# A change to a kernel

A Trainium2 kernel in raw Bass. Each change is traced through the code before it is run; then its result is given, and at the end why.

## The inputs

From the reference program:

~~~python
D_MODEL = 1024
BATCH = 1
SEQ = 256
DEPTH = 1
CHUNK = 64
MEM_LEN = 256
FOX_HEADS = 8
FOX_HEAD_DIM = 64
FOX_WIDTH = FOX_HEADS * FOX_HEAD_DIM
POOL_WIDTH = D_MODEL - FOX_WIDTH
POOL_WINDOWS = (2, 4, 8, 16)
POOL_GROUPS = len(POOL_WINDOWS)
POOL_GROUP_DIM = POOL_WIDTH // POOL_GROUPS
IN_COLS = 3 * FOX_WIDTH + POOL_WIDTH + FOX_HEADS
MEM_HEADS = 4
MEM_HEAD_DIM = 128
MEM_WIDTH = MEM_HEADS * MEM_HEAD_DIM
D_FF = ((-(-8 * D_MODEL // 3) + 255) // 256) * 256
Q_BLOCK = 128
EPS = 1e-6
DEPTH_2 = 2
N_A_LAYERS = DEPTH_2 // 2
N_B_LAYERS = DEPTH_2 - N_A_LAYERS
HEAD_DIM = 64
N_HEADS = D_MODEL // (2 * HEAD_DIM)
D_FF_2 = 2816
CONV_WIDTH = 3
NORM_EPS = 1e-6
_drawn_inputs = setup_inputs
def setup_inputs(seed=0):
    out = dict(first_inputs(seed))
    for name, value in second_inputs(seed + 1).items():
        if name != "x":
            out[name + "_2"] = value
    return out
def setup_inputs(seed=0):
    import zlib
    import numpy as np
    out = dict(_drawn_inputs(seed))
    spreads = {}
    factors = {'g_q_fox': 3.135,
     'g_k_fox': 3.151,
     'g_mem_q': 6.713,
     'g_mem_kv': 4.337,
     'g_q_mem': 6.553,
     'g_k_mem': 6.325,
     'g_ffn': 5.26,
     'kv_norm_g_2': 28.392,
     'attn_subln_g_2': 39.512,
     'norm_g_2': 6.601,
     'attn_lambda_2': 8.0}
    for name, (base, spread) in spreads.items():
        noise = np.random.default_rng([zlib.crc32(name.encode()), seed]).standard_normal(out[name].shape)
        drawn = base * np.exp(spread * noise) if base else spread * noise
        out[name] = __import__('jax').numpy.asarray(drawn.astype(out[name].dtype))
    for name, factor in factors.items():
        out[name] = (out[name] * factor).astype(out[name].dtype)
    return out
~~~

## The kernel

This version passes the check below. Parts that the changes do not touch are left out, as marked.

~~~python
import math
from contextlib import ExitStack
import numpy as np
import concourse.bass as bass
from concourse import mybir
F32 = mybir.dt.float32
F32R = mybir.dt.float32r
ALU = mybir.AluOpType
ACT = mybir.ActivationFunctionType
AX = mybir.AxisListType
P = 128
S = 256
TOKS = S // P
D = 1024
KD = D // P
HALF = 512
# ... lines 17 to 24 left out
RING = 3
UNIT = 2048
U_IN, U_MK, U_OUT, U_MV0, U_MQ, U_MV1, U_MO = 0, 8, 10, 14, 15, 17, 18
# ... lines 28 to 60 left out
def build(nc, a, out):
# ... lines 62 to 65 left out
    with ctx:
        def sb(name, shape, dt=F32):
            return ctx.enter_context(nc.sbuf_tensor(name, shape, dt))
        def sem(name):
            return ctx.enter_context(nc.semaphore(name))
        raw = [sb(f"w_raw{s}", [P, UNIT]) for s in range(RING)]
# ... lines 72 to 77 left out
        Z = sb("Z", [P, TOKS, 4 * HALF])
# ... lines 79 to 91 left out
        work = sb("work", [P, 4096])
        junk = sb("junk", [P, HALF])
        tmp = sb("tmp", [P, TOKS, HALF])
# ... lines 95 to 129 left out
        scores = [work[:, 384 * i:384 * i + 384] for i in range(4)]
        probs = [work[:, 1536 + 384 * i:1920 + 384 * i] for i in range(4)]
        pT = [work[:, 3072 + 512 * i:3584 + 512 * i] for i in range(2)]
        gate = work[:, 0:512].rearrange("p (t c) -> p t c", t=2)
        actn = work[:, 512:1024].rearrange("p (t c) -> p t c", t=2)
        uT = work[:, 1024:1024 + 4 * (S + 2)].rearrange("p (k t) -> p k t", k=4)
        convx = QT
        qz_g = [QT[:, :, :].rearrange("p (c m) t -> p m c t", m=2),
                Z[:, :, 0:D].rearrange("p m (c t) -> p m c t", c=4)]
        mprobs = [work[:, 512 * i:512 * i + 512] for i in range(4)]
        PAD = 8
        pool_rows = Z[:, :, 0:2 * (PAD + S)].rearrange("p t (g c) -> p t g c", g=2)
        poolT = [pool_rows[:, g // 2, g % 2, :] for g in range(4)]
        kt_hi = KT[:, 4:8, :].rearrange("p c t -> p (c t)")
        win = [kt_hi[:, (PAD + S) * i:(PAD + S) * (i + 1)] for i in range(2)]
        win16 = [Z[:, i, 2 * (PAD + S):3 * (PAD + S)] for i in range(2)]
        wmean = kt_hi[:, 2 * (PAD + S):2 * (PAD + S) + S]
        mixT = gpost[:, :].rearrange("p (g t) -> p g t", g=4)
        osq = Z[:, :, 2 * HALF:3 * HALF]
        conv_places = [Z[:, :, 0:512], Z[:, :, 512:1024], Z[:, :, 1024:1536], Z[:, :, 1536:2048],
                       nat[:, :, 0:512], nat[:, :, 512:1024]]
        k_nat = [Z[:, :, 0:512], Z[:, :, 512:1024]]
        q_nat = [Z[:, :, 1024:1536], Z[:, :, 1536:2048]]
        B = [ctx.enter_context(nc.psum_tensor(f"B{i}", [P, HALF], F32)) for i in range(6)]
        T = [ctx.enter_context(nc.psum_tensor(f"T{i}", [P, HALF], F32)) for i in range(2)]
        PAIR = [(B[0], B[1]), (B[2], B[3]), (B[4], B[5])]
        TURN = [T[0], T[1], B[4], B[5]]
        TURN_LATE = [T[0], T[1], B[2], B[3]]
        TURN_MEM = [T[1], B[5], B[4], B[2]]
        def turn_banks(name):
            return {"ffn0": TURN_MEM, "ffn4": TURN_LATE}.get(name, TURN)
        GU = PAIR[2]
        FILL = PAIR[1]
        OUTP = (PAIR[0], PAIR[1])
        MQB, MVB = PAIR[0], PAIR[1]
        MO0, MO1 = (B[2], B[3]), (B[0], B[1])
        MOP = ((MO0[0], MO1[0]), (MO0[1], MO1[1]))
        F0 = (B[3], B[0])
        AO = (PAIR[0], PAIR[2])
# ... lines 169 to 174 stand in the diff
        in_id, in_small, in_const = sem("ident_in"), sem("small_in"), sem("const_in")
        in_gain, in_xgain = sem("gain_rows_in"), sem("mix_gain_row_in")
        gain_T, gain_ok = sem("gains_turned"), sem("gains_ready")
        post_in = sem("post_gain_in")
        mem_t, mem_hi, mem_lo = sem("mem_chunks_turned"), sem("mem_T_hi_written"), sem("mem_T_lo_written")
        mo_t, mo_hi, mo_lo = sem("mem_out_turned"), sem("mem_out_T_hi_written"), sem("mem_out_T_lo_written")
        mix_t, mix_hi, mix_lo = sem("fox_out_turned"), sem("fox_T_hi_written"), sem("fox_T_lo_written")
        pool_hi, pool_lo = sem("pool_T_hi_written"), sem("pool_T_lo_written")
        fill_tok0 = sem("fill_group_tok0_done")
        mv_tok0 = sem("memory_values_tile0_done")
        t_done, xt_hi, xt_lo = sem("chunk_turned"), sem("xt_hi_written"), sem("xt_lo_written")
        ssq, rstd = sem("row_squares_summed"), sem("row_rstd_ready")
        h_up = sem("h_part_updated")
        tok0_done = sem("sum_tok0_half_done")
        mq_tok0 = sem("memory_queries_tok0_done")
        ev_a, ev_d = sem("group_evacuated_tok0"), sem("group_evacuated_tok1")
        hn_sq, hn_sum, hn_r, hn_x = sem("head_squared"), sem("head_summed"), sem("head_rstd"), sem("head_normed")
        ht, ht_a, ht_d = sem("heads_turned"), sem("heads_T_bank0_out"), sem("heads_T_bank1_out")
        wf_hi_s, wf_lo_s = sem("wf_hi_written"), sem("wf_lo_written")
        f_done, f_raw, f_out = sem("f_product"), sem("f_product_out"), sem("f_logit_out")
        f_act, f_log = sem("f_exp_ln"), sem("f_log_ready")
        c_done, c_out, c_hi = sem("cumsum_done"), sem("cumsum_out"), sem("cumsum_hi_written")
        logf_0, sel_ok = sem("log_f_zeroed"), sem("selectors_ready")
        pt_done, pt_out = sem("pool_turned"), sem("pool_T_out")
        mixed_ok, py_done = sem("pool_mixed"), sem("pool_product")
        mixed16_ok, pads16_ok = sem("widest_window_mixed"), sem("widest_window_pads_zero")
        at_s, at_x, at_e, at_r, at_c, at_v = (sem("scores_done"), sem("row_max_ready"),
                                                    sem("exp_done"), sem("probs_turned"), sem("probs_T_out"),
                                                    sem("values_done"))
        at_o, at_a = sem("attention_out"), sem("diff_probs_ready")
        pads_ok = sem("pool_pads_zero")
        eps_l = sem("eps_sum2_ready")
        kv_t, kv_hi, kv_lo = sem("kv_chunks_turned"), sem("kv_T_hi_written"), sem("kv_T_lo_written")
        q_t, q_hi, q_lo = sem("q_chunks_turned"), sem("q_T_hi_written"), sem("q_T_lo_written")
        ao_t, ao_hi, ao_lo = sem("head_pair_turned"), sem("head_pair_T_hi_written"), sem("head_pair_T_lo_written")
        qz_ok = sem("query_halves_zeroed")
# ... lines 211 to 222 left out
        EV_IN, EV_MEMKV, EV_CIN, EV_K, EV_Q0, EV_V0, EV_Q1, EV_V1 = 0, 4, 6, 12, 14, 15, 16, 17
        EV_P = EV_IN + 3
        SLOTS = ((2, 3), (3, 2), (1, 1), (2, 1), (1, 1), (2, 1), (1, 1), (1, 3))
        HN_D = 5
        FILL_Q, FILL_V = ((3, 3), (3, 4)), ((2, 3), (3, 3), (2, 1), (2, 0))
        @block.sync
        def _(sp):
            def load(u, slot, parts):
                if not (isinstance(u, int) and u < RING):
                    sp.wait_ge(*((w0_lo, 4 * u - 8) if isinstance(u, int) and u < RING + 2 else (w_lo, u - RING - 1)))
                for dst, src in parts:
                    sp.dma_start(dst, src).then_inc(w_loaded[slot], 16)
            def k_unit(u, w, k0, col):
                v = w.rearrange("(k p) f -> p k f", p=P)
                r = raw[u % RING][:, :].rearrange("p (k c) -> p k c", k=4)
                load(u, u % RING, [(r[:, i:i + 2, :], v[:, k0 + i:k0 + i + 2, col:col + HALF]) for i in (0, 2)])
            def ffn(u0, w_gu, w_dn):
                gu = w_gu.rearrange("(k p) f -> p k f", p=P)
                def up(j, u, slot, k0):
                    r = raw[slot][:, :].rearrange("p (k c) -> p k c", k=4)
                    load(u, slot, [(r[:, :, 0:256], gu[:, k0:k0 + 4, bass.ds(j * 256, 256)]),
                                   (r[:, :, 256:512], gu[:, k0:k0 + 4, bass.ds(j * 256 + FF, 256)])])
                def down(j, u, slot):
                    rows = w_dn[bass.ds(j * 256, 256), :].rearrange("(k p) f -> p k f", p=P)
                    load(u, slot, [(raw[slot][:, D * k:D * k + D], rows[:, k, :]) for k in range(2)])
                up(0, u0, u0 % RING, 0)
                up(0, u0 + 1, (u0 + 1) % RING, 4)
                def step(i):
                    up(i + 1, u0 + 2 + 3 * i, (u0 + 2) % RING, 0)
                    up(i + 1, u0 + 3 + 3 * i, (u0 + 3) % RING, 4)
                    down(i, u0 + 4 + 3 * i, (u0 + 4) % RING)
                with sp.Fori(0, FJ - 2) as i:
                    step(i)
                step(FJ - 2)
                down(FJ - 1, u0 + 32, (u0 + 32) % RING)
            def k_groups(u0, w, cols):
                for g, col in enumerate(cols):
# ... lines 260 to 270 stand in the diff
            k_groups(U_MK, a["w_mem_kv"][0], (0,))
            for n, (k0, col) in enumerate(((4, 0), (4, 512), (0, 0), (0, 512))):
                k_unit(U_OUT + n, a["w_out"][0], k0, col)
            k_unit(U_MV0, a["w_mem_kv"][0], 0, 512)
            k_groups(U_MQ, a["w_mem_q"][0], (0,))
            k_unit(U_MV1, a["w_mem_kv"][0], 4, 512)
            k_unit(U_MO, a["w_mem_out"][0], 0, 0)
            k_unit(U_MO + 1, a["w_mem_out"][0], 0, 512)
            ffn(U_FFN[0], a["w_gate_up"][0], a["w_down"][0])
            ffn(U_FFN[1], a["ffn_w_gu_2"][0, 0], a["ffn_w_down_2"][0, 0])
            k_groups(U_CIN, a["conv_w_in_2"][0], (0, 1024, 2048, 1536, 2560, 512))
            k_groups(U_COUT, a["conv_w_out_2"][0], (0, 512))
            ffn(U_FFN[2], a["ffn_w_gu_2"][0, 1], a["ffn_w_down_2"][0, 1])
            ffn(U_FFN[3], a["ffn_w_gu_2"][1, 0], a["ffn_w_down_2"][1, 0])
            k_groups(U_K, a["w_kv_2"], (0, 512))
            k_groups(U_Q0, a["attn_w_q_2"][0], (0,))
            k_groups(U_V0, a["w_kv_2"], (1024,))
            k_groups(U_Q1, a["attn_w_q_2"][0], (512,))
            k_groups(U_V1, a["w_kv_2"], (1536,))
            for n, (k0, col) in enumerate(((0, 0), (0, 512), (4, 0), (4, 512))):
                k_unit(U_O + n, a["attn_w_o_2"][0], k0, col)
            ffn(U_FFN[4], a["ffn_w_gu_2"][1, 1], a["ffn_w_down_2"][1, 1])
            for t in range(TOKS):
                for half in range(2):
                    sp.wait_ge(h_up, h_ready("out", t, half))
                    sp.dma_start(out[0, t * P:t * P + P, half * HALF:half * HALF + HALF],
                                 h[:, t, half * HALF:half * HALF + HALF]).then_inc(out_done, 16)
            sp.wait_ge(out_done, 64)
        @block.gpsimd
        def _(pool):
            steps = [0]
            def link(ins):
                steps[0] += 1
                ins.then_inc(pool_step, 1)
                pool.wait_ge(pool_step, steps[0])
            for o, n in ((G_MEMKV, "g_mem_kv"), (G_MEMQ, "g_mem_q"), (G_FFN, "g_ffn")):
                pool.dma_start(grow2[o - G_ROWS1:o - G_ROWS1 + 8, :],
# ... lines 308 to 323 left out
            with nc.allow_non_contiguous_dma(reason="8 columns of w_in"):
                pool.dma_start(wf[:, :, :], a["w_in"][0].rearrange("(k p) f -> p k f", p=P)[:, :, 2048:2056])\
# ... lines 326 to 429 left out
        def _(act):
            act.dma_start(ident[:, :], a["c_ident"]).then_inc(in_id, 16)
            act.dma_start(grow2[0:8, :], a["g_mix"][0].rearrange("(k c) -> k c", c=P)).then_inc(in_xgain, 16)
            def split(u, slot, n, to=None):
# ... lines 434 to 438 left out
                act.activation(whi[slot if to is None else to][:, :], raw[slot][:, :], ACT.Copy).then_inc(w_hi, 1)
# ... lines 440 to 443 left out
            def turned_hi(name, gain_cols, t, k0=0, k1=KD):
                for k in range(k0, min(k1, CHUNKS[name])):
# ... lines 446 to 448 left out
                    act.activation(xhi[:, k, t * P:t * P + P], turn_banks(name)[k // 2][:, (k % 2) * P:(k % 2) * P + P], ACT.Copy,
                                   scale=gains[:, g:g + 1]).then_inc(xt_hi, 1)
            def tok_squares(stat, src, t, waits):
                for half in range(2):
# ... lines 453 to 456 left out
                    act.activation(junk[:, :], src(t, half), ACT.Square, scale=math.sqrt(MEAN[stat] / D),
                                   accum_out=SS[:, ST[stat], t, half:half + 1]).then_inc(ssq, 1)
            def h_squares(stat, reader, t):
                waits = [(in_x[t], 16)] * 2 if reader == "x" else [(h_up, h_ready(reader, t, half)) for half in range(2)]
                tok_squares(stat, lambda t, half: h[:, t, half * HALF:half * HALF + HALF], t, waits)
# ... lines 462 to 474 left out
            def evac(e, u_last, dst, pair, stat):
                act.wait_ge(w_used, u_last + 1)
                act.wait_ge(rstd, 2 * ST[stat] + 1)
                act.activation(dst, pair[0][:, :], ACT.Copy, scale=RS[:, ST[stat], 0:1]).then_inc(ev_a, 1)
# ... lines 479 to 484 left out
            def heads_out(n, dst, gain_col=None, scale=1.0, bank=T[0]):
                act.wait_ge(ht, 2 * n + 1)
                g = scale if gain_col is None else gains[:, gain_col:gain_col + 1]
                act.activation(dst, bank[:, :].rearrange("p (c t) -> p c t", c=2), ACT.Copy, scale=g)\
                    .then_inc(ht_a, 1)
            def mem_round_hi(r):
                t, k0 = r // 2, 4 * (r % 2)
                act.wait_ge(mem_t, r + 1)
                for j in range(4):
                    g = G_MEMKV + k0 + j
                    act.activation(yhi[:, k0 + j, t * P:t * P + P], T[1][:, j * P:j * P + P], ACT.Copy,
                                   scale=gains[:, g:g + 1]).then_inc(mem_hi, 1)
            def mem_squares(t):
                tok_squares("mem", lambda t, half: nat[:, t, half * HALF:half * HALF + HALF], t, [(in_mem[t], 16)] * 2)
            def fill_evac(g, dst, stat):
                act.wait_ge(fill_tok0, g + 1)
                act.wait_ge(rstd, 2 * ST[stat] + 1)
                act.activation(dst, FILL[0][:, :], ACT.Copy, scale=RS[:, ST[stat], 0:1]).then_inc(ev_a, 1)
            def fox_queries_out():
                act.wait_ge(ht, 2 * HT_QF + 1)
                act.wait_ge(qz_ok, 2)
                for m in range(2):
                    r = slice(m * FOX_DH, m * FOX_DH + FOX_DH)
                    ins = act.activation(qz_g[0][r, m, 0:2, :], T[0][r, :].rearrange("p (c t) -> p c t", c=2), ACT.Copy,
                                         scale=gains[r, G_QF:G_QF + 1])
                ins.then_inc(ht_a, 1)
            def probs_out(r0, i, cols, bank=None):
                act.wait_ge(at_r, r0 + i + 1)
                if i >= 2:
                    act.wait_ge(at_v, r0 + i - 1)
                src = T[i % 2] if bank is None else bank
                act.activation(pT[i % 2][:, 0:cols], src[:, 0:cols], ACT.Copy).then_inc(at_c, 1)
            def causal_exp(x0, i, src, sign=1.0):
                act.wait_ge(at_x, x0 + 2 * i + 2)
                for t, c0, c1 in ((0, 0, 128), (1, 128, 384)):
                    col = 2 * i + t
                    act.activation(probs[i % 4][:, c0:c1], src[:, c0:c1], ACT.Exp,
                                   bias=nmax[:, col:col + 1], scale=sign, accum_out=lsum[:, col:col + 1]).then_inc(at_e, 1)
            def fox_exp(i):
# ... lines 524 to 529 stand in the diff
                    turned_hi("x", lambda k: G_MIX + k, 0, k, k + 2)
                    act.wait_ge(in_w0[k // 2], 16)
                c = slice(k % 4 * HALF, k % 4 * HALF + HALF)
                act.activation(whi[k // 4][:, c], raw[k // 4][:, c], ACT.Copy).then_inc(w0_hi, 1)
            h_squares("h0", "x", 0)
            turned_hi("x", lambda k: G_MIX + k, 1)
            split_at(2)
            h_squares("h0", "x", 1)
            for t in range(TOKS):
                act.dma_start(nat[:, t, :], a["mem"][0, t * P:t * P + P, :]).then_inc(in_mem[t], 16)
            act.wait_ge(in_small, 64)
            act.activation(wfhi[:, :, :], wf[:, :, :], ACT.Copy).then_inc(wf_hi_s, 1)
            split_at(3)
            evac(EV_IN, 1, Z[:, 0, 0:512], PAIR[0], "h0")
            act.wait_ge(sel_ok, 2)
            head_square(0, Z[:, :, 0:512], EV_IN)
            act.wait_ge(f_done, 1)
            act.activation(fT[:, :], T[0][0:FOX_H, 0:S], ACT.Copy).then_inc(f_raw, 1)
            split_at(4, 5)
            act.wait_ge(f_out, 3)
            act.activation(fl[:, 2, :], fl[:, 1, :], ACT.Exp, scale=-1.0).then_inc(f_act, 1)
            act.wait_ge(lam_ok, 2)
            act.activation(lam4[:, 2:4], lam4[:, 0:2], ACT.Exp).then_inc(lam_ok, 1)
            act.wait_ge(f_act, 1)
            act.activation(fl[:, 3, :], fl[:, 2, :], ACT.Ln, bias=1.0).then_inc(f_act, 1)
            evac(EV_IN + 1, 3, Z[:, 0, 512:1024], PAIR[1], "h0")
            act.wait_ge(gain_ok, 6)
            fox_queries_out()
            head_square(1, Z[:, :, 512:1024], EV_IN + 1)
            split_at(6)
            mem_round_hi(0)
            split_at(7)
            act.wait_ge(c_done, 1)
            act.activation(cT[0:CK, :], B[3][0:CK, 0:S], ACT.Copy).then_inc(c_hi, 1)
            evac(EV_IN + 2, 5, Z[:, 0, 1536:2048], PAIR[2], "h0")
            heads_out(HT_KF, KT[:, 0:2, :], G_KF)
            split_at(8)
            fox_exp(0)
            for i in range(FOX_H):
# ... lines 569 to 578 left out
                elif i == 2:
                    act.wait_ge(pt_done, 1)
                    act.activation(pool_rows[:, 0, :, PAD:PAD + S], T[1][:, :].rearrange("p (c t) -> p c t", c=2), ACT.Copy)\
# ... lines 582 to 588 left out
                elif i == 6:
                    act.wait_ge(py_done, 1)
                    act.wait_ge(w_used, U_IN + 8)
                    for g in range(4):
                        act.activation(xhi[:, 4 + g, :], B[g // 2][:, g % 2 * S:g % 2 * S + S], ACT.Copy,
                                       scale=gains[:, G_POOL + g:G_POOL + g + 1]).then_inc(pool_hi, 1)
            fill_evac(1, nat[:, 0, HALF:D], "mem")
            split_at(12)
            head_square(2, nat[:, :, HALF:D], EV_MEMKV)
            for t in range(TOKS):
                act.wait_ge(mix_t, t + 1)
                act.activation(xhi[:, 0:4, t * P:t * P + P], T[t][:, :].rearrange("p (k c) -> p k c", k=4), ACT.Copy)\
# ... lines 601 to 603 left out
            heads_out(HT_KM, memKT[:, 0:2, :], G_KM, bank=B[4])
            split_at(15)
            def query_squares(t):
# ... lines 607 to 609 left out
                act.activation(SQ[:, t * HALF:t * HALF + HALF], MQB[t][:, :], ACT.Square,
                               scale=RS[:, ST["h1"], t:t + 1]).then_inc(hn_sq, 1)
            def mem_exp(t, g):
                act.wait_ge(at_x, M_X + 2 * t + g + 1)
                for i in (2 * g, 2 * g + 1):
                    col = MEM_H * t + i
                    act.activation(mprobs[i][:, t * S:t * S + S], B[4 + g][:, i % 2 * S:i % 2 * S + S], ACT.Exp,
                                   bias=nmax[:, col:col + 1], accum_out=lsum[:, col:col + 1]).then_inc(at_e, 1)
            def mem_probs_out(t):
                if t:
                    act.wait_ge(at_v, FOX_H + 2)
                for g in range(2):
                    act.wait_ge(at_r, M_R + 2 * t + g + 1)
                    act.activation(pT[g][:, :], T[g][:, :], ACT.Copy).then_inc(at_c, 1)
            def mem_out_hi(t):
                act.wait_ge(mo_t, t + 1)
                act.activation(xhi[:, 0:4, t * P:t * P + P], T[1 - t][:, :].rearrange("p (k c) -> p k c", k=4), ACT.Copy)\
# ... lines 627 to 635 left out
            act.activation(QT[:, 0:4, 0:P], T[0][:, :].rearrange("p (c t) -> p c t", c=4), ACT.Copy,
# ... lines 637 to 644 left out
            act.activation(memV[:, 0, :], MVB[0][:, :], ACT.Copy, scale=RS[:, ST["mem"], 0:1]).then_inc(ev_a, 1)
# ... lines 646 to 658 left out
            def kv_round_hi(r):
                t, k0 = r // 2, 4 * (r % 2)
                act.wait_ge(kv_t, r + 1)
                for j in range(4):
                    g = G_KV + k0 + j
                    ins = act.activation(yhi[:, k0 + j, t * P:t * P + P], T[1][:, j * P:j * P + P], ACT.Copy,
                                         scale=gains[:, g:g + 1])
                ins.then_inc(kv_hi, 1)
            def ffn(f, stat, reader, gain, k0=0, kv=False):
# ... lines 668 to 678 left out
                def act_out(j, hi=ahi[:, :]):
                    act.wait_ge(act_t, FJ * f + j + 1)
                    act.activation(hi, T[0][:, :], ACT.Copy).then_inc(act_hi, 1)
# ... lines 682 to 712 left out
            def conv_u_out(p):
# ... lines 714 to 719 left out
                act.activation(uT[:, 2 * p % 4:2 * p % 4 + 2, 2:2 + S], u, ACT.Copy)
                for k in (2 * p, 2 * p + 1):
                    ins = act.activation(convx[:, k, :], u[:, k % 2, :], ACT.Copy,
                                         scale=gains[:, G_CONV + 16 + k:G_CONV + 17 + k])
                ins.then_inc(conv_u, 1)
            def conv_hi(p):
                act.wait_ge(conv_x, p + 1)
                act.wait_ge(w_used, U_CIN + 11 if p < 2 else U_CIN + 12)
                act.activation(xhi[:, 2 * p:2 * p + 2, :], convx[:, 2 * p:2 * p + 2, :], ACT.Copy).then_inc(xt_hi, 2)
# ... lines 729 to 753 left out
            def q_round_hi(j):
                act.wait_ge(q_t, j + 1)
                for c in range(2):
                    g = n2(1, 2) + 2 * j + c
                    ins = act.activation(xhi[:, 2 * j + c, :], T[j % 2][:, c * S:c * S + S], ACT.Copy,
                                         scale=gains[:, g:g + 1])
                ins.then_inc(q_hi, 1)
            def queries_out(g, bank):
                act.wait_ge(ht, 2 * (HT_QD + g) + 1)
                act.wait_ge(qz_ok, 2 * g + 4)
                for m in range(2):
                    r = slice(m * DIFF_DH, m * DIFF_DH + DIFF_DH)
                    for c in range(2):
                        ins = act.activation(qz_g[g][r, m, c, :], bank[r, c * S:c * S + S], ACT.Copy,
# ... lines 768 to 780 left out
            heads_out(HT_KD, KT[:, 0:2, :], bank=B[4])
# ... lines 782 to 788 left out
            evac(EV_V0, U_V0 + 1, VD[:, 0, 0:HALF], PAIR[0], "h6")
            def o_squares(p):
# ... lines 791 to 793 left out
                act.activation(osq[:, p % 2, :], B[p][:, :], ACT.Square).then_inc(hn_sq, 1)
            def heads_hi(p):
                act.wait_ge(ao_t, p + 1)
                act.activation(xhi[:, 2 * p:2 * p + 2, :], T[1][:, :].rearrange("p (c t) -> p c t", c=2), ACT.Copy,
# ... lines 798 to 828 left out
            evac(EV_V1, U_V1 + 1, VD[:, 0, HALF:D], PAIR[1], "h6")
# ... lines 830 to 849 left out
        def _(dve):
# ... lines 851 to 855 left out
            def split(u, slot, to=None):
                dve.wait_ge(w_hi, u - 1)
                o = slot if to is None else to
                dve.tensor_tensor(wlo[o][:, :], raw[slot][:, :], whi[o][:, :].bitcast(F32), ALU.subtract)\
# ... lines 860 to 883 left out
                split_at(u0 + 2)
            def evac(e, u_last, dst, pair, stat):
                dve.wait_ge(w_used, u_last + 1)
                dve.wait_ge(rstd, 2 * ST[stat] + 2)
                dve.tensor_scalar(dst, pair[1][:, :], RS[:, ST[stat], 1:2], None, ALU.mult).then_inc(ev_d, 1)
            def head_sum(n, heads, dh):
                dve.wait_ge(hn_sq, n + 1)
                dve.tensor_reduce(HS[:, n, 0:TOKS * heads], SQ[:, :].rearrange("p (h d) -> p h d", d=dh), AX.X, ALU.add)\
                    .then_inc(hn_sum, 1)
            def head_scale(n, x, heads, dh):
                dve.wait_ge(hn_r, n + 1)
                v = x.rearrange("p t (h d) -> p t h d", d=dh)
                for t in range(TOKS):
                    r = HR[:, n, t * heads:(t + 1) * heads].unsqueeze(2).to_broadcast([P, heads, dh])
                    dve.tensor_tensor(v[:, t], v[:, t], r, ALU.mult).then_inc(hn_x, 1)
            def heads_out(n, dst, gain_col=None, scale=1.0, bank=T[1]):
                dve.wait_ge(ht, 2 * n + 2)
                g = scale if gain_col is None else gains[:, gain_col:gain_col + 1]
                dve.tensor_scalar(dst, bank[:, :].rearrange("p (c t) -> p c t", c=2), g, None, ALU.mult)\
                    .then_inc(ht_d, 1)
            def h_update(reader, u_last, t, pairs=PAIR):
                for half in range(2):
                    dve.wait_ge(*((w_used, u_last + 1) if t else (tok0_done, 2 * H_UP[reader] + half + 1)))
                    part = h[:, t, half * HALF:half * HALF + HALF]
                    dve.tensor_tensor(part, part, pairs[half][t][:, :], ALU.add).then_inc(h_up, 1)
            def post_update(b, stat, reader, t, pairs=PAIR):
                if t == 0:
                    dve.wait_ge(post_in, 16 * (b + 1))
                else:
                    dve.wait_ge(h_up, h_ready(reader, 0, 1))
                for half in range(2):
                    c = slice(half * HALF, half * HALF + HALF)
                    dve.wait_ge(ssq, 4 * ST[stat] + 2 * t + half + 1)
                    ins = dve.tensor_tensor(tmp[:, half, :], pairs[half][t][:, :], gpost[:, c], ALU.mult)
                link(ins)
                dve.wait_ge(rstd, 2 * ST[stat] + t + 1)
                for half in range(2):
# ... lines 921 to 926 stand in the diff
            dve.memset(qz_g[0][FOX_DH:P, 0], 0.0).then_inc(qz_ok, 1)
            dve.memset(qz_g[0][0:FOX_DH, 1], 0.0).then_inc(qz_ok, 1)
            dve.wait_ge(gain_T, 1)
            dve.tensor_copy(gains[:, G_MIX:G_MIX + 8], T[0][:, 0:8]).then_inc(gain_ok, 1)
            dve.wait_ge(gain_ok, 2)
            def mem_round_lo(r):
                t, k0 = r // 2, 4 * (r % 2)
                dve.wait_ge(mem_hi, 4 * r + 4)
                for j in range(4):
                    g, x = G_MEMKV + k0 + j, slice(t * P, t * P + P)
                    dve.scalar_tensor_tensor(out=ylo[:, k0 + j, x], in0=T[1][:, j * P:j * P + P],
                                             scalar=gains[:, g:g + 1], in1=yhi[:, k0 + j, x].bitcast(F32),
                                             op0=ALU.mult, op1=ALU.subtract).then_inc(mem_lo, 1)
            def fill_evac(unit, dst, stat):
                dve.wait_ge(w_used, unit + 1)
                dve.wait_ge(rstd, 2 * ST[stat] + 2)
                dve.tensor_scalar(dst, FILL[1][:, :], RS[:, ST[stat], 1:2], None, ALU.mult).then_inc(ev_d, 1)
            def widest_window():
                src = poolT[3]
                for level in range(4):
                    d = 1 << level
                    dst = win16[level % 2]
                    link(dve.tensor_tensor(dst[:, PAD:PAD + S], src[:, PAD:PAD + S], src[:, PAD - d:PAD + S - d], ALU.add))
                    src = dst
                dve.scalar_tensor_tensor(out=mixT[:, 3, 16:S], in0=src[:, PAD + 16:PAD + S], scalar=1.0 / WINDOWS[3],
                                         in1=poolT[3][:, PAD + 16:PAD + S], op0=ALU.mult, op1=ALU.subtract)
                link(dve.tensor_tensor(src[:, PAD:PAD + 16], src[:, PAD:PAD + 16], cnt16[:, 3, :], ALU.mult))
                dve.tensor_tensor(mixT[:, 3, 0:16], src[:, PAD:PAD + 16], poolT[3][:, PAD:PAD + 16], ALU.subtract)\
                    .then_inc(mixed16_ok, 1)
            def masked_max(i, src, mask, scale):
                for t, c0, c1 in ((0, 0, 128), (1, 128, 384)):
                    col = 2 * i + t
                    dve.tensor_tensor_reduce(out=scores[i % 4][:, c0:c1], in0=src[:, c0:c1], in1=mask[:, c0:c1],
                                             op0=ALU.add, op1=ALU.min, scale=scale, scalar=3.0e38,
                                             accum_out=nmax[:, col:col + 1]).then_inc(at_x, 1)
            def row_max(i, src):
# ... lines 963 to 966 left out
            def fox_max(i):
# ... lines 968 to 970 left out
                masked_max(i, B[i % 2], foxmask, -1.0)
            for k in range(KD):
# ... lines 973 to 975 left out
                c = slice(k % 4 * HALF, k % 4 * HALF + HALF)
                dve.tensor_tensor(wlo[k // 4][:, c], raw[k // 4][:, c], whi[k // 4][:, c].bitcast(F32), ALU.subtract)\
# ... lines 978 to 992 left out
            for i in range(2):
                link(dve.tensor_tensor(work[:, 64 * i:64 * i + DIFF_DH], lamp[:, 2 * i, :], lamp[:, 2 * i + 1, :], ALU.mult))
                dve.reduce_sum(lam4[:, i:i + 1], work[:, 64 * i:64 * i + DIFF_DH], AX.X).then_inc(lam_ok, 1)
# ... lines 996 to 1029 left out
            dve.tensor_tensor(cT[low, :], B[3][low, 0:S], cT[low, :].bitcast(F32), ALU.subtract).then_inc(c_out, 1)
# ... lines 1031 to 1037 left out
            for i in range(FOX_H):
# ... lines 1039 to 1046 left out
                elif i == 1:
                    fill_evac(U_IN + 7, Z[:, 1, 1024:1536], "h0")
# ... lines 1049 to 1063 left out
                elif i == 6:
                    dve.wait_ge(pool_hi, 4)
                    for g in range(4):
                        dve.scalar_tensor_tensor(out=xlo[:, 4 + g, :], in0=B[g // 2][:, g % 2 * S:g % 2 * S + S],
# ... lines 1068 to 1070 left out
            fill_evac(U_MK + 1, nat[:, 1, HALF:D], "mem")
            def values_out(e0, count, v0, heads, dh):
# ... lines 1073 to 1076 left out
                for t in range(TOKS):
                    dve.tensor_tensor(nat[:, t, 0:HALF].rearrange("p (h d) -> p h d", d=dh),
                                      B[4 + t][:, :].rearrange("p (h d) -> p h d", d=dh),
# ... lines 1080 to 1088 left out
            head_scale(2, nat[:, :, HALF:D], MEM_H, MEM_DH)
            split_at(14)
            heads_out(HT_KM, memKT[:, 2:4, :], G_KM, bank=B[5])
            def query_sum(t):
                c = slice(t * MEM_H, t * MEM_H + MEM_H)
                dve.wait_ge(hn_sq, 3 + t + 1)
                dve.tensor_reduce(HS[:, 3, c], SQ[:, t * HALF:t * HALF + HALF].rearrange("p (h d) -> p h d", d=MEM_DH),
                                  AX.X, ALU.add).then_inc(hn_sum, 1)
            def query_scale(t):
                c = slice(t * MEM_H, t * MEM_H + MEM_H)
                dve.wait_ge(hn_r, 3 + t + 1)
                dve.tensor_tensor(Z[:, t, 0:HALF].rearrange("p (h d) -> p h d", d=MEM_DH),
                                  MQB[t][:, :].rearrange("p (h d) -> p h d", d=MEM_DH),
                                  HR[:, 3, c].unsqueeze(2).to_broadcast([P, MEM_H, MEM_DH]), ALU.mult).then_inc(hn_x, 1)
            def mem_max(t, g):
                dve.wait_ge(at_s, M_S + 2 * t + g + 1)
                col = MEM_H * t + 2 * g
                dve.tensor_reduce(nmax[:, col:col + 2], B[4 + g][:, :].rearrange("p (h c) -> p h c", h=2), AX.X, ALU.max,
# ... lines 1107 to 1111 left out
            def mem_out(t):
                c = slice(MEM_H * t, MEM_H * t + MEM_H)
                dve.wait_ge(at_v, FOX_H + 2 * t + 2)
                dve.tensor_tensor(nat[:, t, 0:HALF].rearrange("p (h d) -> p h d", d=MEM_DH),
# ... lines 1116 to 1289 left out
            heads_out(HT_KD, KT[:, 2:4, :], bank=B[5])
# ... lines 1291 to 1297 left out
            evac(EV_V0, U_V0 + 1, VD[:, 1, 0:HALF], PAIR[0], "h6")
# ... lines 1299 to 1317 left out
            def o_norm(p):
                dve.wait_ge(hn_r, HN_D + p + 1)
                r = HR[:, 4, 4 * p:4 * p + 4].rearrange("p (t h) -> p t h", t=TOKS).unsqueeze(3)
                dve.tensor_tensor(nat[:, :, p * S:p * S + S].rearrange("p t (h d) -> p t h d", d=P),
                                  B[p][:, :].rearrange("p (t h d) -> p t h d", t=TOKS, d=P),
# ... lines 1323 to 1329 left out
            def diff_max(m):
                if m < 2 * DIFF_H:
# ... lines 1332 to 1334 left out
                    masked_max(m, B[4 + m % 2], dist, -slopes[m // 2])
# ... lines 1336 to 1363 left out
            evac(EV_V1, U_V1 + 1, VD[:, 1, HALF:D], PAIR[1], "h6")
# ... lines 1365 to 1373 left out
            combine(7)
            o_norm(2)
            heads_lo(2)
            split_at(U_O + 3)
            o_sum(3)
            o_norm(3)
            heads_lo(3)
            split_at(U_O + 4, U_O + 5)
            ffn(4, "h8", "ffn4", n2(1, 4), lambda t: post_update(4, "y4", "ffn4", t, AO))
            for t in range(TOKS):
                post_update(5, "y5", "out", t)
        @block.tensor
        def _(pe):
            def turn(name, t, j, src, waits):
                for w in waits(t, j // 2):
                    pe.wait_ge(*w)
                if t:
                    pe.wait_ge(xt_lo, XT[name] + 2 * j + 2)
                for k in (2 * j, 2 * j + 1):
                    ins = pe.transpose(turn_banks(name)[j][:, (k % 2) * P:(k % 2) * P + P], src[:, t, k * P:k * P + P], ident[:, :])
                ins.then_inc(t_done, 1)
            def product(bank, s, c, k, t, first, last, hi=xhi, lo=xlo):
                x = slice(t * P, t * P + P)
                pe.matmul(bank[:, :], lo[:, k, x], whi[s][:, c], start=first, stop=False)
                pe.matmul(bank[:, :], hi[:, k, x], wlo[s][:, c], start=False, stop=False)
                return pe.matmul(bank[:, :], hi[:, k, x], whi[s][:, c], start=False, stop=last)
            def columns(k):
                return slice(k % 4 * HALF, k % 4 * HALF + HALF)
            def k_unit(u, banks, k0, hi=xhi, lo=xlo):
                pe.wait_ge(w_lo, u - 1)
                for k in range(k0, k0 + 4):
                    for t in range(TOKS):
                        ins = product(banks[t], u % RING, columns(k), k, t, k == 0, k == KD - 1, hi, lo)
                ins.then_inc(w_used, 1)
            def group(u, banks):
                k_unit(u, banks, 0)
                k_unit(u + 1, banks, 4)
# ... lines 1411 to 1416 stand in the diff
                            pe.wait_ge(w0_lo, k + 1)
                        elif t == 0 and k % 4 == 0:
                            pe.wait_ge(w_lo, u + k // 4 - 1)
                        pe.wait_ge(xt_lo, XT[name] + t * KD + k + 1)
                        ins = product(banks[t], home(u + k // 4), columns(k), k, t, k == 0, k == KD - 1)
                        if t and k % 4 == 3:
                            ins.then_inc(w_used, 1)
                        if tok0 and t == 0 and k == KD - 1:
                            ins.then_inc(tok0, 1)
                        if halves and t == 0 and k == 3:
                            turn(name, 0, 2, src, waits)
                            turn(name, 0, 3, src, waits)
                        if t == 0 and k in turn_at:
                            turn(name, 1, 2 * turn_at.index(k), src, waits)
                            turn(name, 1, 2 * turn_at.index(k) + 1, src, waits)
            def last_group(u, banks):
                for t in range(TOKS):
                    for k in range(KD):
                        if t == 0 and k % 4 == 0:
                            pe.wait_ge(w_lo, u + k // 4 - 1)
                        ins = product(banks[t], (u + k // 4) % RING, columns(k), k, t, k == 0, k == KD - 1)
                        if t and k % 4 == 3:
                            ins.then_inc(w_used, 1)
                        if t == 0 and k in (0, KD - 1):
                            ins.then_inc(tok0_done, 1)
            def h_waits(reader):
                return lambda t, half: [(h_up, h_ready(reader, t, half))]
            def evacuated(e):
                pe.wait_ge(ev_a, e + 1)
                pe.wait_ge(ev_d, e + 1)
            def heads_turn(n, src, banks=T):
                for b in range(2):
                    for c in range(2):
                        for t in range(TOKS):
                            col = (2 * b + c) * P
                            ins = pe.transpose(banks[b][:, (2 * c + t) * P:(2 * c + t) * P + P],
# ... lines 1453 to 1465 left out
            def fill(n0, n1):
                for n in range(n0, n1):
                    g, m = n // 16, n % 16
                    u, t, k = U_IN + 6 + n // 8, m % 8 // 4, m // 8 * 4 + m % 4
# ... lines 1470 to 1476 left out
                    elif m == 4 and g:
                        pe.wait_ge(ev_d, EV_P + g)
                    if n == 16:
                        pe.wait_ge(mem_lo, 16)
                    hi, lo = (yhi, ylo) if g else (xhi, xlo)
                    ins = product(FILL[t], u % RING, columns(k), k, t, k == 0, k == KD - 1, hi, lo)
                    if m % 8 == 7:
                        ins.then_inc(w_used, 1)
                    elif m == 11:
                        ins.then_inc(fill_tok0, 1)
            def causal_turn(i, src, done, bank=None):
                for b in range(3):
                    ins = pe.transpose((T[i % 2] if bank is None else bank)[:, b * P:b * P + P], src[:, b * P:b * P + P],
                                       ident[:, :])
                ins.then_inc(done, 1)
            def causal_values(i, out0, out1, v):
                pe.matmul(out0, pT[i % 2][:, 0:P], v[:, 0, :], start=True, stop=True)
                pe.matmul(out1, pT[i % 2][:, P:2 * P], v[:, 0, :], start=True, stop=False)
                pe.matmul(out1, pT[i % 2][:, 2 * P:3 * P], v[:, 1, :], start=False, stop=True).then_inc(at_v, 1)
            def fox_scores(i):
                c, q = i // 2, qz_g[0][:, i % 2, i // 2, :]
                if i >= 2:
                    pe.wait_ge(at_x, 2 * i - 2)
                b = B[i % 2]
                for t, lo, width in ((0, 0, P), (1, P, S)):
                    pe.matmul(b[:, lo:lo + width], q[:, t * P:t * P + P], KT[:, c, 0:width], start=t == 0, stop=False)
                for t, lo, width in ((0, 0, P), (1, P, S)):
                    ins = pe.matmul(b[:, lo:lo + width], selr[i // 4][:, i % 4, :], cT[:, 0:width], start=False, stop=t == 1)
                ins.then_inc(at_s, 1)
            def fox_values(i):
                pe.wait_ge(at_c, i + 1)
                d = slice(64 * i, 64 * i + 64)
                causal_values(i, B[4][:, d], B[5][:, d], Z[:, :, 1536 + 64 * i:1600 + 64 * i])
            def pool_turn(b):
                for c in range(2):
                    for t in range(TOKS):
# ... lines 1513 to 1518 stand in the diff
            pe.wait_ge(gain_ok, 2)
            first_group(U_IN, "x", PAIR[0], h, lambda t, half: [(in_x[t], 16)])
            pe.wait_ge(in_gain, 14 * 16)
            pe.transpose(T[0][:, 0:G_ROWS1], grow1[0:G_ROWS1, :], ident[0:G_ROWS1, 0:G_ROWS1])
            pe.transpose(T[0][:, 128:128 + G_ROWS2], grow2[0:G_ROWS2, :], ident[0:G_ROWS2, 0:G_ROWS2])\
                .then_inc(gain_T, 1)
            k_unit(U_IN + 2, PAIR[1], 0)
            pe.wait_ge(wf_lo_s, 1)
            pe.wait_ge(gain_ok, 4)
            f = T[0][0:FOX_H, 0:S]
            for k in range(KD):
                pe.matmul(f, wfhi[:, k, :], xlo[:, k, :], start=k == 0, stop=False)
                pe.matmul(f, wflo[:, k, :], xhi[:, k, :], start=False, stop=False)
                ins = pe.matmul(f, wfhi[:, k, :], xhi[:, k, :], start=False, stop=k == KD - 1)
            ins.then_inc(f_done, 1)
            for k in range(4, KD):
                if k == 4:
                    pe.wait_ge(w_lo, U_IN + 2)
                if k == 6:
                    pe.wait_ge(f_raw, 1)
                    for t in range(TOKS):
                        ins = pe.transpose(T[1][:, 8 * t:8 * t + 8], fT[:, t * P:t * P + P], ident[0:FOX_H, 0:FOX_H])
                    ins.then_inc(f_done, 1)
                for t in range(TOKS):
                    ins = product(PAIR[1][t], (U_IN + 3) % RING, columns(k), k, t, False, k == KD - 1)
            ins.then_inc(w_used, 1)
            pe.wait_ge(f_out, 2)
            pe.wait_ge(hn_x, 2)
            heads_turn(HT_QF, Z[:, :, 0:512])
            k_unit(U_IN + 4, PAIR[2], 0)
            t_free_heads(HT_QF)
            mem_round(0)
            pe.wait_ge(f_log, 2)
            pe.wait_ge(in_const, 80)
            evacuated(EV_IN + 1)
            for j in range(TOKS):
                ins = pe.matmul(B[3][0:CK, 0:S], logf[:, j, :], tri[:, j, :], start=j == 0, stop=j == 1)
            ins.then_inc(c_done, 1)
            k_unit(U_IN + 5, PAIR[2], 4)
# ... lines 1558 to 1570 left out
            for i in range(FOX_H):
                if i == 7:
# ... lines 1573 to 1576 left out
                    for g in range(4):
                        ins = pe.matmul(B[g // 2][:, g % 2 * S:g % 2 * S + S], wpool[:, g, :], mixT[:, g, :], start=True,
# ... lines 1579 to 1625 left out
            heads_turn(HT_KM, nat[:, :, HALF:D], PAIR[2])
# ... lines 1627 to 1651 left out
            def mem_scores(t, g):
                for i in (2 * g, 2 * g + 1):
                    ins = pe.matmul(B[4 + g][:, i % 2 * S:i % 2 * S + S], QT[:, i, t * P:t * P + P], memKT[:, i, :],
# ... lines 1655 to 1752 left out
            def ffn(f, reader, waits, kv=False):
# ... lines 1754 to 1762 left out
                def down(slot, t, half, first=False, last=False):
                    hi, lo = (last_hi, last_lo) if last else (ahi, alo)
                    for k in range(2):
                        c = slice(k * D + half * HALF, k * D + half * HALF + HALF)
# ... lines 1767 to 1906 left out
            def diff_scores(m):
# ... lines 1908 to 1915 left out
                b = B[4 + m % 2]
# ... lines 1917 to 1920 left out
            def diff_values(i):
                pe.wait_ge(at_c, D_R + i + 1)
                o = B[i // 2][:, :].rearrange("p (t h d) -> p t h d", t=TOKS, d=P)[:, :, i % 2, :]
# ... lines 1924 to 2041 left out
_INS = ["x", "mem", "g_mix", "w_in", "b_forget", "g_q_fox", "g_k_fox", "w_pool", "pool_scale", "w_out", "g_mem_q",
# ... lines 2043 to 2077 left out
~~~

## The check

Each version is built for the chip and then run in the instruction-level simulator with its race detector on. The run must end, and the outputs must be finite and agree with the reference within bounds. A version can fail by a data race, a semaphore race, a deadlock, NaN or inf, wrong values, a read of memory that it has not written, or a refusal by the build. The simulator fills memory that was never written with NaN and refuses most reads of bytes that still belong to an earlier tile. The race detector takes semaphore waits and drains, with what follows from them, as order. Queue order serves between TensorE's matmuls and transposes, except in the row-tile case below; on another engine it does not order a compute instruction's write after an earlier compute instruction's read, whatever the distance. It also counts as data races, when nothing orders them, two engines on one PSUM bank and 32-partition quadrant, reads included; two matmuls from different row tiles of one tiling mode into one bank and quadrant; and two Pool instructions in which different Q7 cores both read or both write the same 16 partitions, the cores being counted from each operand's start partition. A wait on an engine's compute instruction covers its earlier compute instructions. Most reads of SBUF or PSUM bytes last written under another tensor's name are refused, padding included.

## Change 1, to the kernel above

~~~diff
--- before.py
+++ after.py
@@ -169,6 +169,7 @@
         w_loaded = [sem(f"w_loaded{s}") for s in range(RING)]
         w_hi, w_lo, w_used = sem("w_hi_written"), sem("w_lo_written"), sem("w_unit_used")
         in_w0 = [sem(f"w_in_rows{i}_in") for i in range(4)]
+        zero_ok = sem("zeros_ready")
         w0_hi, w0_lo = sem("first_w_hi_written"), sem("first_w_lo_written")
         in_mem = [sem(f"mem_tok{t}_in") for t in range(TOKS)]
         in_x = [sem(f"x_tok{t}_in") for t in range(TOKS)]
@@ -260,11 +261,12 @@
                     k_unit(u0 + 2 * g, w, 0, col)
                     k_unit(u0 + 2 * g + 1, w, 4, col)
             w_in = a["w_in"][0].rearrange("(k p) f -> p k f", p=P)
-            for t in range(TOKS):
-                sp.dma_start(h[:, t, :], a["x"][0, t * P:t * P + P, :]).then_inc(in_x[t], 16)
-                for i in (0, 2):
-                    sp.dma_start(raw[t][:, i * HALF:i * HALF + 2 * HALF].rearrange("p (k c) -> p k c", k=2),
-                                 w_in[:, 4 * t + i:4 * t + i + 2, 0:HALF]).then_inc(in_w0[2 * t + i // 2], 16)
+            for n in range(4):
+                if n % 3 == 0:
+                    sp.dma_start(h[:, n // 3, :], a["x"][0, n // 3 * P:n // 3 * P + P, :]).then_inc(in_x[n // 3], 16)
+                c = n % 2 * 2 * HALF
+                sp.dma_start(raw[n // 2][:, c:c + 2 * HALF].rearrange("p (k c) -> p k c", k=2),
+                             w_in[:, 2 * n:2 * n + 2, 0:HALF]).then_inc(in_w0[n], 16)
             k_unit(U_IN + 2, a["w_in"][0], 0, 512)
             k_unit(U_IN + 3, a["w_in"][0], 4, 512)
             k_groups(U_IN + 4, a["w_in"][0], (1024, 1536))
@@ -524,6 +526,9 @@
                 if i >= 4:
                     act.wait_ge(at_r, i - 3)
                 causal_exp(0, i, scores[i % 4], -1.0)
+            act.wait_ge(zero_ok, 1)
+            act.activation(junk[:, 0:P], work[:, 0:P], ACT.Copy).then_inc(zero_ok, 1)
+            act.wait_ge(zero_ok, 2)
             act.wait_ge(gain_ok, 2)
             for k in range(KD):
                 if k % 2 == 0:
@@ -921,6 +926,7 @@
                     c = slice(half * HALF, half * HALF + HALF)
                     dve.scalar_tensor_tensor(out=h[:, t, c], in0=tmp[:, half, :], scalar=RS[:, ST[stat], t:t + 1],
                                              in1=h[:, t, c], op0=ALU.mult, op1=ALU.add).then_inc(h_up, 1)
+            dve.memset(work[:, 0:P], 0.0).then_inc(zero_ok, 1)
             dve.memset(win[0], 0.0).then_inc(pads_ok, 1)
             dve.memset(win[1], 0.0).then_inc(pads_ok, 1)
             dve.memset(gains[:, G_ONE:G_ONE + 1], 1.0).then_inc(gain_ok, 1)
@@ -1411,6 +1417,8 @@
             def first_group(u, name, banks, src, waits, halves=False, tok0=None, turned=False, turn_at=(5, 7)):
                 for j in range(0 if turned else 2 if halves else 4):
                     turn(name, 0, j, src, waits)
+                if u == U_IN:
+                    keep_warm(8)
                 for t in range(TOKS):
                     for k in range(KD):
                         if t == 0 and u == U_IN:
@@ -1513,6 +1521,11 @@
                         col = 1024 + (2 * b + c) * P
                         ins = pe.transpose(T[1][:, (2 * c + t) * P:(2 * c + t) * P + P], Z[:, t, col:col + P], ident[:, :])
                 ins.then_inc(pt_done, 1)
+            def keep_warm(n):
+                for _ in range(n):
+                    pe.matmul(B[3][:, 0:P], work[:, 0:P], work[:, 0:P], start=True, stop=True)
+            pe.wait_ge(zero_ok, 1)
+            keep_warm(14)
             pe.wait_ge(in_id, 16)
             pe.wait_ge(in_xgain, 16)
             pe.transpose(T[0][:, 0:8], grow2[0:8, :], ident[0:8, 0:8]).then_inc(gain_T, 1)
~~~

### Trace

**Step 1. The hunks in order.**
- Hunk 1 adds a semaphore, `zero_ok`.
- Hunk 2 reorders the sync engine's first loads: `h`, `raw[0]`, `raw[1]`, `in_x[0..1]`, `in_w0[0..3]`.
- Hunk 3 has ScalarE wait for `zero_ok`, copy `work[:, 0:P]` into `junk[:, 0:P]`, increment `zero_ok` and wait for 2.
- Hunk 4 has VectorE zero `work[:, 0:P]` and increment `zero_ok`.
- Hunk 5 puts `keep_warm(8)` in `first_group` when `u == U_IN`.
- Hunk 6 defines `keep_warm`, whose matmuls read `work[:, 0:P]` twice and write `B[3][:, 0:P]`, and calls `keep_warm(14)` after a wait for `zero_ok`.

**Step 2. Do the reordered loads fill the same bytes and semaphores?**
Old loop:
- t=0: x tile 0; rows 0:2 to `raw[0][:, 0:1024]` on `in_w0[0]`; rows 2:4 to `raw[0][:, 1024:2048]` on `in_w0[1]`.
- t=1: x tile 1; rows 4:6 to `raw[1][:, 0:1024]` on `in_w0[2]`; rows 6:8 to `raw[1][:, 1024:2048]` on `in_w0[3]`.

New loop:
- n=0: 0 % 3 is 0, so x tile 0 goes out on `in_x[0]`. Then c=0, `raw[0]`, rows 0:2, `in_w0[0]`.
- n=1: c = 1·2·512 = 1024, `raw[0]`, rows 2:4, `in_w0[1]`.
- n=2: c=0, `raw[1]`, rows 4:6, `in_w0[2]`.
- n=3: 3 % 3 is 0 and 3 // 3 is 1, so x tile 1 goes out on `in_x[1]`. Then c=1024, `raw[1]`, rows 6:8, `in_w0[3]`.

Every pair of bytes and semaphore is as before, each semaphore receives one 16, and the 1024-column view splits into k=2, c=512. Only tile 1 of x moves, to the place before the last weight piece. Its consumers wait for it by `in_x[1]` (`lambda t, half: [(in_x[t], 16)]`). The sync queue waits for nothing here, so the moved load cannot hold up a consumer for ever.

**Step 3. Can different increments meet one wait on `zero_ok`?**
There are two increments. VectorE's memset takes 0 to 1. ScalarE's copy takes 1 to 2, and stands behind `act.wait_ge(zero_ok, 1)`. So the first increment is always the memset's. TensorE's `wait_ge(zero_ok, 1)` may see 1 or 2, and either implies the memset. The wait for 2 needs both. No clear is printed. This is unambiguous.

**Step 4. Can the new waits deadlock?**
The memset is the first printed VectorE instruction after the helper definitions, with no printed wait in front of it. Lines 851 to 855 are left out; they precede the helper `split`. TensorE's new wait precedes its first transpose, and ScalarE's precedes `gain_ok`. Neither feeds the memset in the printed code. After `zero_ok` reaches 1, ScalarE's copy runs without further need, gives 2, and ScalarE continues. `keep_warm` itself waits for nothing. No cycle appears.

**Step 5. Are the new operands legal and initialised?**
`work` is F32 `[P, 4096]`, and its first 128 columns are zeroed on all 128 partitions. The matmul takes K=128, M=128, N=128 and writes 128 fp32 columns, 512 bytes, inside one bank. F32 operands from `work` already feed matmuls: `pT` in `causal_values`. ScalarE reads 128 columns of zeros and writes 128 of `junk`, which is 512 wide. `keep_warm` is a closure defined before either call executes. `U_IN` is 0, and `u == U_IN` selects the first group only. The new reads use `work`'s own name and bytes written by the memset.

**Step 6. Does the dirty `B[3]` harm the next group?**
After 14 + 8 matmuls, `B[3][:, 0:128]` holds zeros and its written-bits are set. The next printed use is `k_unit(U_IN + 2, PAIR[1], 0)`, where `PAIR[1]` is `(B[2], B[3])`. At k=0 `product` has `start=True`, which the Trainium skill's PSUM page says clears the bits of the whole bank over the written quadrants and overwrites. The first group itself accumulates in `PAIR[0]`, so no open group is cleared. The turns between the two `keep_warm` calls go to `turn_banks("x")`, which is `TURN`: T0, T1, B4, B5. ScalarE and VectorE therefore read those banks during the warm matmuls, not B3.

Two TensorE writes from different row tiles of one tiling mode into one bank and quadrant would be a conflict when nothing orders them. Every `keep_warm` matmul uses all 128 rows, and so does `product`. The short transpose of `grow2[0:8, :]` writes T0. Queue order is enough here.

**Step 7. Does the `junk` write race with the squares?**
`tok_squares` writes `junk[:, :]` on ScalarE, a write after the copy's write. `act.wait_ge(zero_ok, 2)` is met only once the copy has completed, and stands before `h_squares("h0", "x", 0)`. Ordered.

**Step 8. Who overwrites `work[:, 0:128]` after these reads?**
VectorE does: `link(dve.tensor_tensor(work[:, 64 * i:64 * i + DIFF_DH], ...))`, so i=0 and i=1 cover columns 0 to 127. Three accesses must come before it.

- The memset, on the same engine. VectorE's split in the `for k in range(KD)` loop reads `whi`, whose writer increments `w0_hi`; that ScalarE write follows its `zero_ok` waits. A wait on `w0_hi` carries the memset with it. The exact wait is in left-out lines 973 to 975, yet the read of `whi` needs it.
- ScalarE's copy read, by the same chain, since `zero_ok` was 2 before any `w0_hi`.
- TensorE's reads, where the second `keep_warm` is the later one. The tile-0 turns come before it, so their `t_done` covers only the first 14.

**Step 9. What covers the last eight matmuls?**
In `first_group`, tile 1's turns come at k = 5 and 7 of t=0, after `keep_warm(8)`. ScalarE's `turned_hi("x", ..., 1)` needs those turns and precedes `split_at(2)` and `wfhi`. Any VectorE wait on the xt_hi of tile 1, or on ScalarE's later work, covers the eight matmuls; the skill says matmuls complete in program order.

VectorE must produce tile 1's `xlo`, because `pe.wait_ge(xt_lo, XT[name] + t * KD + k + 1)` gates tile 1, without which `w_used` does not reach 2. The `lam` writes come after lines 978 to 992, left out, where VectorE's counterpart of tile 1 and unit 2 would fall. The ordering wait itself is not printed. No printed line shows the `lam` write without such a wait.

**Step 10. Other writers of `work`.**
`scores[0]` starts at column 0. `fox_max(0)` consumes `B[0]` scores that follow the whole first group in TensorE order. Pool's lines 326 to 429 are left out and cannot be inspected; no printed Pool line names `work`.

**Step 11. Weighing.**
The loads map identically, the semaphore has one possible order, `B[3]` is restarted before use, and `junk` is guarded. The riskiest new access is the second `keep_warm`'s read of `work[:, 0:P]` against VectorE's `lam` products. It closes through tile 1's turns after `keep_warm(8)` and the VectorE work on tile 1, whose wait is not printed. The forecast is a pass; a data race at that place is the main alternative.

Verdict before the run: it passes the check (chance of passing: 86 in 100).

### Result

The version passed the check.

## Why change 1 passed

A near version failed with a data race:

~~~text
PsumBankConflict: PSUM bank conflict (core 0): Activation READ(T1) and the earlier PE WRITE(T1) both use PSUM bank 7, partitions 0-31, and nothing orders them: the earlier instruction is PE instruction #33 and engine Activation is only synchronized with PE instructions through #21.
Prior Instruction I-3436 :  PE Matmult out=[dt.float32@T1_set:[[512, 128], [1, 128]]] in=[dt.float32@work_set:[[4096, 128], [1, 128]], dt.float32@work_set:[[4096, 128], [1, 128]]] start_tensor_calc=True stop_tensor_calc=True tile_size=(128, 128) tile_position=(0, 0) 
[cut]
~~~

From that version to this one:

~~~diff
--- before.py
+++ after.py
@@ -528,5 +528,6 @@
                 causal_exp(0, i, scores[i % 4], -1.0)
             act.wait_ge(zero_ok, 1)
-            act.activation(junk[:, 0:P], work[:, 0:P], ACT.Copy)
+            act.activation(junk[:, 0:P], work[:, 0:P], ACT.Copy).then_inc(zero_ok, 1)
+            act.wait_ge(zero_ok, 2)
             act.wait_ge(gain_ok, 2)
             for k in range(KD):
@@ -1523,7 +1524,7 @@
             def keep_warm(n):
                 for _ in range(n):
-                    pe.matmul(T[1][:, 0:P], work[:, 0:P], work[:, 0:P], start=True, stop=True)
+                    pe.matmul(B[3][:, 0:P], work[:, 0:P], work[:, 0:P], start=True, stop=True)
             pe.wait_ge(zero_ok, 1)
-            keep_warm(16)
+            keep_warm(14)
             pe.wait_ge(in_id, 16)
             pe.wait_ge(in_xgain, 16)
~~~

The version could most easily have broken at the bank that the warm-up matmuls write. In `first_group`, `keep_warm(8)` runs right after the tile-0 turns, while ScalarE evacuates those turned chunks from `turn_banks("x")`, which is `TURN = [T[0], T[1], B[4], B[5]]`. The line that keeps it right is `pe.matmul(B[3][:, 0:P], work[:, 0:P], work[:, 0:P], start=True, stop=True)`: `B[3]` is not in `TURN`, and no printed line reads it until `PAIR[1]` is restarted with `start=True`.

The near version wrote `T[1][:, 0:P]` instead. Its message shows an Activation read of T1 against a PE write to T1 whose two operands are `work`, with Activation synchronized with PE only through #21 while the write is #33. ScalarE's wait covers the turn, not the warm matmuls queued after it; likely the read is `turned_hi` on chunk 2 or 3. The rule, from the PSUM page and the message, is that two engines on one bank and quadrant need an order.

The added `.then_inc(zero_ok, 1)` and `act.wait_ge(zero_ok, 2)` order the copy's `junk` write before the squares' writes, and the copy's `work` read before later work. The message says nothing of them.

The trace in hindsight. The forecast was right. Step 6 decided it: it listed the `TURN` banks and concluded that the engines read those "during the warm matmuls, not B3", which is exactly the near version's fault avoided. Steps 8 and 9 rested on left-out lines for the wait that orders the `lam` products after the `work` reads; step 4 left lines 851 to 855 unseen and step 10 the Pool lines. The pass settles these doubts for the checker: no race on `work`, no deadlock. It settles nothing about the chip, which was not run.

To carry over. When filler matmuls are added on TensorE, list which PSUM banks other engines may still be reading at each call, and check that the filler's bank is none of them and is restarted with `start=True` before its next real use.
